# A change to a kernel

A Trainium2 kernel in Tile for eight cores. Each change is traced through the code before it is run; then its result is given, and at the end why.

## The inputs

From the reference program:

~~~python
D_MODEL = 2048
BATCH = 1
SEQ = 256
DEPTH = 1
RET_HEADS = 8
RET_DK = 128
RET_DV = 256
RET_CHUNK = 128
ROPE_BASE = 10000.0
MOBA_HEADS = 16
MOBA_HD = 128
MOBA_BLOCK = 256
MOBA_TOPK = 3
MOBA_Q_CHUNK = 64
D_FF = 5632
CONV_WIDTH = 3
NORM_EPS = 1e-6
GN_EPS = 1e-5
RET_QK_W = RET_HEADS * RET_DK
RET_V_W = RET_HEADS * RET_DV
MOBA_W = MOBA_HEADS * MOBA_HD
IN_SPLITS = (RET_QK_W, RET_QK_W, RET_V_W, RET_V_W, MOBA_W, MOBA_W, MOBA_W, D_MODEL, D_MODEL)
IN_WIDTH = sum(IN_SPLITS)
IN_OFFSETS = [int(o) for o in np.cumsum(IN_SPLITS)[:-1]]
kernel_name = "hybrid_retention_moba_convffn_block"
_drawn_inputs = setup_float32
def setup_float32(seed: int = 0) -> dict:
    key = jax.random.key(0)
    ks = jax.random.split(key, 18)
    f32 = jnp.float32
    L, D = DEPTH, D_MODEL
    def nrm(k, shape, scale):
        return jax.random.normal(k, shape, f32) * scale
    return {
        "x": nrm(ks[0], (BATCH, SEQ, D), 1.0),
        "c": nrm(ks[1], (BATCH, D), 1.0),
        "ada_w": nrm(ks[2], (L, D, 6 * D), 0.01),
        "ada_b": nrm(ks[3], (L, 6 * D), 0.01),
        "mix_norm_pre": 1.0 + nrm(ks[4], (L, D), 0.05),
        "mix_norm_post": 1.0 + nrm(ks[5], (L, D), 0.05),
        "w_in": nrm(ks[6], (L, D, IN_WIDTH), D ** -0.5),
        "ret_w_o": nrm(ks[7], (L, RET_V_W, D), RET_V_W ** -0.5),
        "moba_w_o": nrm(ks[8], (L, MOBA_W, D), MOBA_W ** -0.5),
        "w_out": nrm(ks[9], (L, D, D), D ** -0.5),
        "ffn_norm_pre": 1.0 + nrm(ks[10], (L, D), 0.05),
        "ffn_norm_post": 1.0 + nrm(ks[11], (L, D), 0.05),
        "ffn_w_up": nrm(ks[12], (L, D, 2 * D_FF), D ** -0.5),
        "ffn_conv_w": nrm(ks[13], (L, CONV_WIDTH, 2 * D_FF), CONV_WIDTH ** -0.5),
        "ffn_conv_b": nrm(ks[14], (L, 2 * D_FF), 0.01),
        "ffn_w_down": nrm(ks[15], (L, D_FF, D), D_FF ** -0.5),
    }
def setup_float32(seed=0):
    import zlib
    import numpy as np
    out = dict(_drawn_inputs(seed))
    spreads = {}
    factors = {'ffn_conv_b': 7.379}
    for name, (base, spread) in spreads.items():
        noise = np.random.default_rng([zlib.crc32(name.encode()), seed]).standard_normal(out[name].shape)
        drawn = base * np.exp(spread * noise) if base else spread * noise
        out[name] = __import__('jax').numpy.asarray(drawn.astype(out[name].dtype))
    for name, factor in factors.items():
        out[name] = (out[name] * factor).astype(out[name].dtype)
    return out
def setup_inputs():
    return {k: jnp.asarray(v).astype(jnp.bfloat16) for k, v in setup_float32(0).items()}
~~~

## The kernel

This version passes the check below.

~~~python
import ml_dtypes
import numpy as np
import concourse.bass as bass
from concourse import mybir
BF = mybir.dt.bfloat16
F32 = mybir.dt.float32
ACT = mybir.ActivationFunctionType
ALU = mybir.AluOpType
G = [list(range(8))]
D = 2048
def input_shard_spec():
    return {}
def _tables():
    bf = ml_dtypes.bfloat16
    t = {}
    t["ident"] = np.eye(128, dtype=np.float32).astype(bf)
    inv = 10000.0 ** (-np.arange(64, dtype=np.float64) / 64)
    ang = inv[:, None] * np.arange(256)[None, :]
    cos, sin = np.cos(ang), np.sin(ang)
    t["rope"] = np.stack(
        [np.concatenate([cos, cos], 0), np.concatenate([sin, -sin], 0)], 1
    ).astype(np.float32).astype(bf)
    h = np.arange(8)
    logg = np.log1p(-np.exp2(-5.0 - h))
    j = np.arange(128)[:, None]
    i = np.arange(256)[None, :]
    diff = i - j
    dec = np.where(diff[None] >= 0, np.exp(np.maximum(diff, 0)[None] * logg[:, None, None]), 0.0)
    t["dec"] = (dec * 128 ** -0.5).astype(np.float32).astype(bf)
    q = np.arange(128)[:, None]
    k = np.arange(128)[None, :]
    t["cmask"] = np.where(k <= q, 0.0, -1e30).astype(np.float32).astype(bf)
    t["e16"] = np.tile(np.eye(16, dtype=np.float32), (8, 1)).astype(bf)
    grp = np.tile(np.eye(16, dtype=np.float32), (8, 8)) / 2048
    t["grp"] = grp
    return t
def kernel(tc, ins, outs):
    nc = tc.nc
    out = outs[0]
    T = {n: nc.inline_tensor(a, name="tbl_" + n) for n, a in _tables().items()}
    pid = nc.sync.partition_id()
    pida = nc.scalar.partition_id()
    pidg = nc.gpsimd.partition_id()
    bulk = []
    depth = [4]
    def after(i, j):
        tc.add_manual_dep(
            i.ins, j.ins.name,
            mybir.DependencyInfo(mybir.DependencyClass.Sync, mybir.DependencyReason.DATA), reason="order")
    def in_order(i, j):
        tc.add_manual_dep(
            i.ins, j.ins.name,
            mybir.DependencyInfo(mybir.DependencyClass.NoSync, mybir.DependencyReason.DATA), reason="order")
    def bulk_load(dst, src):
        i = nc.sync.dma_start(out=dst, in_=src)
        if len(bulk) >= depth[0]:
            after(i, bulk[-depth[0]])
        bulk.append(i)
        return i
    def xchg(moves, stream, **kw):
        outs_ = [m[0] for m in moves]
        with tc.collective(replica_groups=G, shared_outs=outs_, sems=1, stream=stream) as cc:
            (recv,) = cc.sems
            inc = 0
            for dst, src, kind, pat in moves:
                inc += cc.remote_dma_broadcast_einops(dst, src, remote_sem=recv, **{kind: pat}, **kw)
            trig = cc.last_trigger
            cc.wait_inc(recv, inc, acquire=outs_)
        return trig
    with (
        tc.sbuf_pool(name="cst", bufs=1) as cst,
        tc.sbuf_pool(name="wp", bufs=1) as wp,
        tc.sbuf_pool(name="big", bufs=1) as big,
        tc.sbuf_pool(name="sm", bufs=1) as sm,
        tc.psum_pool(name="pp", bufs=8) as pp,
        tc.manual_schedule(engines={mybir.EngineType.PE, mybir.EngineType.SP}),
    ):
        def ps(shape, dt=F32, name="ps"):
            return pp.tile(shape, dt, name=name, tag="ps")
        _n = [0]
        def st(shape, dt=F32, bufs=2, tag=None):
            _n[0] += 1
            return sm.tile(shape, dt, name=f"{tag}_{_n[0]}", tag=tag, bufs=bufs)
        def r4(shape, name):
            return big.tile(shape, BF, name=name, tag="r4", bufs=5)
        def wtile(tag="w", shape=(128, 16, 256), bufs=8):
            _n[0] += 1
            return wp.tile(list(shape), BF, name=f"{tag}_{_n[0]}", tag=tag, bufs=bufs)
        def kview(w):
            return w[0].rearrange("(t p) c -> p t c", p=128)
        def load_w(w, col, n=256):
            t = wtile()
            v = kview(w)
            for s in range(0, 16, 4):
                bulk_load(t[:, s:s + 4, :], v[:, s:s + 4, bass.ds(pid * n + col, n)])
            return t
        PC = cst.tile([16, 128], BF, name="PC")
        nc.scalar.dma_start(out=PC[:], in_=ins["c"][0].rearrange("(a b) -> a b", b=128))
        ident = cst.tile([128, 128], BF, name="ident")
        nc.scalar.dma_start(out=ident[:], in_=T["ident"][:])
        P1 = cst.tile([40, 128], BF, name="P1")
        ab = ins["ada_b"][0].rearrange("(s r j b) -> s (r j) b", s=6, r=8, j=2)
        nc.gpsimd.dma_start(out=P1[16:20, :], in_=ab[0:2, bass.ds(pidg * 2, 2), :])
        nc.gpsimd.dma_start(out=P1[20:24, :], in_=ab[3:5, bass.ds(pidg * 2, 2), :])
        nc.gpsimd.dma_start(out=P1[24:40, :], in_=ins["ffn_norm_pre"][0].rearrange("(a b) -> a b", b=128))
        nc.gpsimd.dma_start(out=P1[0:16, :], in_=ins["mix_norm_pre"][0].rearrange("(a b) -> a b", b=128))
        nhalf = cst.tile([128, 1], F32, name="nhalf")
        nc.vector.memset(nhalf[:], -0.5)
        warm = cst.tile([128, 1], F32, name="warm")
        nc.scalar.activation(warm[:], nhalf[:], ACT.Tanh)
        xt = [r4([128, D], f"xt{i}") for i in range(2)]
        def load_x(i):
            for c0 in (0, 1024):
                bulk_load(xt[i][:, c0:c0 + 1024], ins["x"][0, 128 * i:128 * (i + 1), c0:c0 + 1024])
        load_x(0)
        load_x(1)
        w_sc1 = load_w(ins["ada_w"], 2048)
        w_sh1 = load_w(ins["ada_w"], 0)
        w_mq = load_w(ins["w_in"], 6144)
        n_gate = len(bulk)
        w_mk = load_w(ins["w_in"], 8192)
        w_mv = load_w(ins["w_in"], 10240)
        w_rqk = wtile()
        for c0 in (0, 128):
            for k0 in (0, 8):
                bulk_load(w_rqk[:, k0:k0 + 8, c0:c0 + 128],
                          kview(ins["w_in"])[:, k0:k0 + 8, bass.ds(pid * 128 + 8 * c0, 128)])
        w_rv = load_w(ins["w_in"], 2048)
        w_rg = load_w(ins["w_in"], 4096)
        w_ga = load_w(ins["w_in"], 12288)
        w_gb = load_w(ins["w_in"], 14336)
        w_mo = load_w(ins["moba_w_o"], 0)
        w_ro = load_w(ins["ret_w_o"], 0)
        w_out = wtile(shape=(128, 2, D))
        for j in range(2):
            for c0 in (0, 1024):
                bulk_load(w_out[:, j, c0:c0 + 1024],
                          ins["w_out"][0][bass.ds(pid * 256 + 128 * j, 128), c0:c0 + 1024])
        w_g1 = load_w(ins["ada_w"], 2 * 2048)
        w_sc2 = load_w(ins["ada_w"], 4 * 2048)
        w_sh2 = load_w(ins["ada_w"], 3 * 2048)
        n_up = len(bulk)
        vu = kview(ins["ffn_w_up"])
        def load_up(ab_, c0, n, k0, k1):
            _n[0] += 1
            t = wp.tile([128, k1 - k0, n], BF, name=f"wu_{_n[0]}", tag="w", bufs=8)
            step = 1024 // n
            for k in range(k0, k1, step):
                ke = min(k + step, k1)
                bulk_load(t[:, k - k0:ke - k0, :], vu[:, k:ke, bass.ds(pid * 704 + ab_ * 5632 + c0, n)])
            return t
        wu0 = [load_up(ab_, 0, 256, 0, 16) for ab_ in range(2)]
        wu1 = [[None, None], [None, None]]
        for ab_ in range(2):
            for kk, (k0, k1) in enumerate(((0, 9), (9, 16))):
                wu1[ab_][kk] = load_up(ab_, 256, 448, k0, k1)
        w_g2 = load_w(ins["ada_w"], 5 * 2048)
        wd = wp.tile([128, 6, D], BF, name="wd")
        nc.vector.memset(wd[64:128, 5, :], 0.0)
        for t in range(5):
            for c0 in (0, 1024):
                bulk_load(wd[:, t, c0:c0 + 1024], ins["ffn_w_down"][0][bass.ds(pid * 704 + 128 * t, 128), c0:c0 + 1024])
        bulk_load(wd[0:64, 5, :], ins["ffn_w_down"][0][bass.ds(pid * 704 + 640, 64), :])
        ones = cst.tile([128, 128], F32, name="ones")
        nc.vector.memset(ones[:], 1.0)
        def rstd_of(ssq, n, eps):
            v = st([128, 1], tag="rv", bufs=4)
            nc.vector.tensor_scalar(v[:], ssq, 1.0 / n, eps, op0=ALU.mult, op1=ALU.add)
            r = st([128, 1], tag="rr", bufs=6)
            nc.gpsimd.tensor_tensor(r[:], v[:], nhalf[:], op=ALU.pow)
            return r
        pt = ps([128, 64], BF)
        nc.tensor.transpose(pt[:, 0:16], PC[:], ident[0:16, 0:16])
        ct = cst.tile([128, 16], F32, name="ct")
        nc.vector.tensor_copy(ct[:], pt[:, 0:16])
        cth = cst.tile([128, 16], F32, name="cth")
        nc.scalar.activation(cth[:], ct[:], ACT.Tanh, scale=0.5)
        csl = cst.tile([128, 16], F32, name="csl")
        nc.vector.scalar_tensor_tensor(csl[:], cth[:], 1.0, ct[:], op0=ALU.add, op1=ALU.mult)
        c16 = cst.tile([128, 16], BF, name="c16")
        nc.vector.tensor_scalar(c16[:], csl[:], 0.5, None, op0=ALU.mult)
        cpad = cst.tile([128, 16, 32], BF, name="cpad")
        nc.vector.memset(cpad[:], 0.0)
        nc.vector.tensor_scalar(cpad[:, :, 0], csl[:], 0.5, None, op0=ALU.mult)
        def ada_rows(w, eng):
            p = ps([128, 256])
            for k in range(16):
                jj = k % 4
                nc.tensor.matmul(p[32 * jj:32 * jj + 32, :], cpad[:, k, :], w[:, k, :],
                                 start=(k < 4), stop=(k >= 12), tile_position=(0, 32 * jj))
            r = st([128, 256], tag="t256", bufs=10)
            if eng == "v":
                nc.vector.tensor_copy(r[:], p[:])
            else:
                nc.scalar.copy(r[:], p[:])
            return r
        uT = big.tile([128, 16, 256], BF, name="uT", tag="u8", bufs=1)
        pxs = [ps([128, 4, 256], BF) for _ in range(4)]
        def x_hat(i):
            s4 = st([128, 4], tag="xss", bufs=2)
            xh = r4([128, D], f"xh{i}")
            for c in range(2):
                b = 1024 * c
                nc.scalar.activation(xh[:, b:b + 512], xt[i][:, b:b + 512], ACT.Square, accum_out=s4[:, 2 * c:2 * c + 1])
                nc.vector.scalar_tensor_tensor(
                    xh[:, b + 512:b + 1024], xt[i][:, b + 512:b + 1024], 1.0, xt[i][:, b + 512:b + 1024],
                    op0=ALU.mult, op1=ALU.mult, accum_out=s4[:, 2 * c + 1:2 * c + 2])
            ss = st([128, 1], tag="xs1", bufs=2)
            nc.vector.reduce_sum(ss[:], s4[:], axis=mybir.AxisListType.X)
            r = rstd_of(ss[:], D, 1e-6)
            for b in (0, 1024):
                nc.vector.tensor_scalar(xh[:, b:b + 1024], xt[i][:, b:b + 1024], r[:], None, op0=ALU.mult)
            for k in range(16):
                nc.tensor.transpose(pxs[k // 4][:, k % 4, 128 * i:128 * i + 128], xh[:, 128 * k:128 * k + 128], ident[:])
        pm = ps([128, 4])
        def ada_cols(w, o, k0, k1, pm=pm):
            for k in range(k0, k1):
                for j_ in range(2):
                    nc.tensor.matmul(pm[:, o + j_:o + j_ + 1], w[:, k, 128 * j_:128 * j_ + 128], c16[:, k:k + 1],
                                     start=(k + o + j_ == 0), stop=(k + o + j_ == 18))
        zw = cst.tile([128, 512], BF, name="zw")
        nc.vector.memset(zw[:], 0.0)
        def warm_pe(n):
            p = ps([128, 512])
            for _ in range(n):
                nc.tensor.matmul(p[:], zw[:, 0:128], zw[:], start=True, stop=True)
        warm_pe(11)
        x_hat(0)
        ada_cols(w_sc1, 0, 0, 8)
        x_hat(1)
        ada_cols(w_sc1, 0, 8, 16)
        nc.tensor.transpose(pt[:, 24:64], P1[:], ident[0:40, 0:40])
        p1t = cst.tile([128, 40], F32, name="p1t")
        nc.vector.tensor_copy(p1t[:], pt[:, 24:64])
        ada_cols(w_sh1, 2, 0, 8)
        ada_cols(w_sh1, 2, 8, 16)
        warm_pe(5)
        def cols_of(dst, r):
            for j_ in range(2):
                nc.tensor.matmul(dst[:, j_:j_ + 1], r[:, 128 * j_:128 * j_ + 128], ones[:, 0:1], start=True, stop=True)
        mod1 = cst.tile([128, 4], F32, name="mod1")
        nc.vector.tensor_tensor(mod1[:, 0:2], pm[:, 0:2], p1t[:, 18:20], op=ALU.add)
        m1 = nc.vector.tensor_tensor(mod1[:, 2:4], pm[:, 2:4], p1t[:, 16:18], op=ALU.add)
        after(bulk[n_gate - 1], m1)
        ev1 = cst.tile([128, 8, 4], F32, name="ev1")
        xchg([(ev1[:], mod1[:], "repeat", "R p f -> S p R f")], "m")
        a1 = cst.tile([128, 16], F32, name="a1")
        sh1 = cst.tile([128, 16], F32, name="sh1")
        nc.vector.scalar_tensor_tensor(
            a1[:].rearrange("p (r j) -> p r j", j=2), ev1[:, :, 0:2], 1.0,
            p1t[:, 0:16].rearrange("p (r j) -> p r j", j=2), op0=ALU.add, op1=ALU.mult)
        nc.vector.tensor_copy(sh1[:].rearrange("p (r j) -> p r j", j=2), ev1[:, :, 2:4])
        for k in range(16):
            src = pxs[k // 4][:, k % 4, :]
            if k % 5 in (1, 3):
                nc.scalar.activation(uT[:, k, :], src, ACT.Identity, scale=a1[:, k:k + 1], bias=sh1[:, k:k + 1])
            else:
                nc.vector.tensor_scalar(uT[:, k, :], src, a1[:, k:k + 1], sh1[:, k:k + 1], op0=ALU.mult, op1=ALU.add)
        def table_load(out, in_):
            after(nc.gpsimd.dma_start(out=out, in_=in_), m1)
        rope = cst.tile([128, 2, 256], BF, name="rope")
        table_load(out=rope[:], in_=T["rope"][:])
        cmask = cst.tile([128, 128], BF, name="cmask")
        table_load(out=cmask[:], in_=T["cmask"][:])
        dec = cst.tile([128, 256], BF, name="dec")
        table_load(out=dec[:], in_=T["dec"][bass.ds(pidg, 1), :, :].rearrange("o p f -> p (o f)"))
        e16 = cst.tile([128, 16], BF, name="e16")
        table_load(out=e16[:], in_=T["e16"][:])
        grp = cst.tile([128, 128], F32, name="grp")
        table_load(out=grp[:], in_=T["grp"][:])
        rowb = cst.tile([16, 4, 256], BF, name="rowb")
        for n_, (nm, off) in enumerate((
                ("ada_b", 2 * 2048), ("mix_norm_post", 0), ("ada_b", 5 * 2048), ("ffn_norm_post", 0))):
            table_load(
                out=rowb[:, n_, :],
                in_=ins[nm][0:1][:, bass.ds(pidg * 256 + off, 256)].to_broadcast([16, 256]))
        xs = []
        for h in range(2):
            t = cst.tile([128, 256], BF, name=f"xs{h}")
            table_load(
                out=t[:], in_=ins["x"][0][bass.ds(pidg * 16 + 128 * h, 16), :].rearrange("a (c f) -> c a f", c=8))
            xs.append(t)
        P2 = cst.tile([44, 128], BF, name="P2")
        for w in range(3):
            for h in range(2):
                r0 = (w * 2 + h) * 5
                table_load(
                    out=P2[r0:r0 + 5, :],
                    in_=ins["ffn_conv_w"][0, w][bass.ds(pidg * 704 + h * 5632, 640)].rearrange("(a b) -> a b", b=128))
                table_load(
                    out=P2[40 + w:41 + w, 64 * h:64 * h + 64],
                    in_=ins["ffn_conv_w"][0, w:w + 1][:, bass.ds(pidg * 704 + h * 5632 + 640, 64)])
        for h in range(2):
            table_load(
                out=P2[30 + 5 * h:35 + 5 * h, :],
                in_=ins["ffn_conv_b"][0][bass.ds(pidg * 704 + h * 5632, 640)].rearrange("(a b) -> a b", b=128))
            table_load(
                out=P2[43:44, 64 * h:64 * h + 64],
                in_=ins["ffn_conv_b"][0:1][:, bass.ds(pidg * 704 + h * 5632 + 640, 64)])
        sel = cst.tile([128, 2, 32], BF, name="sel")
        nc.gpsimd.memset(sel[:], 0.0)
        for c in range(2):
            nc.gpsimd.tensor_copy(sel[:, c, 16 * c:16 * c + 16], e16[:])
        def projT(w, c0):
            p = ps([128, 256])
            for k in range(16):
                nc.tensor.matmul(p[:], w[:, k, c0:c0 + 128], uT[:, k, :], start=(k == 0), stop=(k == 15))
            return p
        def projN(w, i):
            p = ps([128, 256])
            for k in range(16):
                nc.tensor.matmul(p[:], uT[:, k, 128 * i:128 * i + 128], w[:, k, :], start=(k == 0), stop=(k == 15))
            return p
        mqT = big.tile([128, 2, 256], BF, name="mqT")
        mkT = big.tile([128, 2, 256], BF, name="mkT")
        mv = big.tile([128, 2, 256], BF, name="mv")
        o_m = big.tile([128, 2, 256], BF, name="o_m")
        sc = 128 ** -0.5
        def moba_s(hh, qi):
            n = 128 * (qi + 1)
            s = ps([128, n])
            nc.tensor.matmul(s[:], mqT[:, hh, 128 * qi:128 * qi + 128], mkT[:, hh, 0:n], start=True, stop=False)
            nc.tensor.matmul(s[:, n - 128:n], ident[:], cmask[:], start=False, stop=True)
            mx = st([128, 1], tag="mx", bufs=2)
            nc.vector.reduce_max(mx[:], s[:], axis=mybir.AxisListType.X)
            nmx = st([128, 1], tag="nmx", bufs=2)
            nc.vector.tensor_scalar(nmx[:], mx[:], -sc, None, op0=ALU.mult)
            p = st([128, 256], BF, tag="pp", bufs=2)
            sm_ = st([128, 1], tag="psm", bufs=2)
            nc.scalar.activation(p[:, 0:n], s[:], ACT.Exp, scale=sc, bias=nmx[:], accum_out=sm_[:])
            ri = st([128, 1], tag="ri", bufs=2)
            nc.vector.reciprocal(ri[:], sm_[:])
            pn = st([128, 256], BF, tag="pn", bufs=4)
            nc.vector.tensor_scalar(pn[:, 0:n], p[:, 0:n], ri[:], None, op0=ALU.mult)
            return pn
        def moba_t(qi, pn):
            pT = ps([128, 2, 128], BF)
            for kb in range(qi + 1):
                nc.tensor.transpose(pT[:, kb, :], pn[:, 128 * kb:128 * kb + 128], ident[:])
            pTs = st([128, 2, 128], BF, tag="pTs", bufs=4)
            nc.scalar.copy(pTs[:, 0:qi + 1, :], pT[:, 0:qi + 1, :])
            return pTs
        def moba_o(hh, qi, pTs):
            o = ps([128, 128])
            for kb in range(qi + 1):
                nc.tensor.matmul(o[:], mv[:, kb, 128 * hh:128 * hh + 128], pTs[:, kb, :], start=(kb == 0), stop=(kb == qi))
            nc.scalar.copy(o_m[:, hh, 128 * qi:128 * qi + 128], o[:])
        def rope_of(p, dst):
            t1 = st([128, 256], tag="t256", bufs=10)
            t2 = st([128, 256], tag="t256", bufs=10)
            nc.vector.tensor_tensor(t1[:], p[:], rope[:, 0, :], op=ALU.mult)
            nc.vector.tensor_tensor(t2[0:64, :], p[64:128, :], rope[64:128, 1, :], op=ALU.mult)
            nc.vector.tensor_tensor(t2[64:128, :], p[0:64, :], rope[0:64, 1, :], op=ALU.mult)
            nc.vector.tensor_tensor(dst, t1[:], t2[:], op=ALU.add)
        rqT = big.tile([128, 256], BF, name="rqT")
        rkT = big.tile([128, 256], BF, name="rkT")
        rv = big.tile([128, 2, 256], BF, name="rv")
        rg = big.tile([128, 2, 256], BF, name="rg")
        pq = [ps([128, 256]) for _ in range(2)]
        for k in range(16):
            for hh in range(2):
                nc.tensor.matmul(pq[hh][:], w_mq[:, k, 128 * hh:128 * hh + 128], uT[:, k, :], start=(k == 0), stop=(k == 15))
        for hh in range(2):
            nc.scalar.copy(mqT[:, hh, :], pq[hh][:])
        for hh in range(2):
            nc.vector.tensor_copy(mkT[:, hh, :], projT(w_mk, 128 * hh)[:])
        nc.scalar.copy(mv[:, 0, :], projN(w_mv, 0)[:])
        pn = {}
        pn[0, 0] = moba_s(0, 0)
        pn[1, 0] = moba_s(1, 0)
        nc.scalar.copy(mv[:, 1, :], projN(w_mv, 1)[:])
        pn[0, 1] = moba_s(0, 1)
        pn[1, 1] = moba_s(1, 1)
        rope_of(projT(w_rqk, 0), rqT[:])
        pts = {}
        pts[0, 0] = moba_t(0, pn[0, 0])
        pts[1, 0] = moba_t(0, pn[1, 0])
        rope_of(projT(w_rqk, 128), rkT[:])
        pts[0, 1] = moba_t(1, pn[0, 1])
        pts[1, 1] = moba_t(1, pn[1, 1])
        moba_o(0, 0, pts[0, 0])
        moba_o(1, 0, pts[1, 0])
        nc.scalar.copy(rv[:, 0, :], projN(w_rv, 0)[:])
        moba_o(0, 1, pts[0, 1])
        moba_o(1, 1, pts[1, 1])
        om_all = big.tile([128, 8, 2, 256], BF, name="om_all")
        xchg([(om_all[:], o_m[:], "repeat", "R p j t -> S p R j t")], "m")
        nc.scalar.copy(rv[:, 1, :], projN(w_rv, 1)[:])
        sT0 = big.tile([128, 256], BF, name="sT0")
        sT1 = big.tile([128, 128], BF, name="sT1")
        p = ps([128, 256])
        nc.tensor.matmul(p[:], rkT[:, 0:128], rqT[:], start=True, stop=True)
        nc.vector.tensor_tensor(sT0[:], p[:], dec[:], op=ALU.mult)
        p = ps([128, 128])
        nc.tensor.matmul(p[:], rkT[:, 128:256], rqT[:, 128:256], start=True, stop=True)
        nc.vector.tensor_tensor(sT1[:], p[:], dec[:, 0:128], op=ALU.mult)
        for i in range(2):
            p = projN(w_rg, i)
            th = st([128, 256], tag="t256", bufs=10)
            nc.scalar.activation(th[:], p[:], ACT.Tanh, scale=0.5)
            nc.vector.scalar_tensor_tensor(rg[:, i, :], th[:], 1.0, p[:], op0=ALU.add, op1=ALU.mult)
        o_r = big.tile([128, 2, 256], BF, name="o_r")
        ogs = []
        for i in range(2):
            o = ps([128, 256])
            nc.tensor.matmul(o[:], sT0[:, 128 * i:128 * i + 128], rv[:, 0, :], start=True, stop=(i == 0))
            if i:
                nc.tensor.matmul(o[:], sT1[:], rv[:, 1, :], start=False, stop=True)
            bs = st([128, 6], tag="bs", bufs=2)
            nc.vector.bn_stats(bs[:], o[:])
            mv_ = st([128, 2], tag="mvv", bufs=2)
            nc.vector.bn_aggr(mv_[:], bs[:])
            r = rstd_of(mv_[:, 1:2], 1, 1e-5)
            rh = st([128, 1], tag="rh", bufs=2)
            nc.vector.tensor_scalar(rh[:], r[:], 0.5, None, op0=ALU.mult)
            oc = st([128, 256], tag="t256", bufs=10)
            nc.vector.tensor_scalar(oc[:], o[:], mv_[:, 0:1], rh[:], op0=ALU.subtract, op1=ALU.mult)
            og = st([128, 256], BF, tag="og", bufs=2)
            nc.vector.tensor_tensor(og[:], oc[:], rg[:, i, :], op=ALU.mult)
            ogs.append(og)
        sg = [big.tile([128, 2, 256], BF, name=nm) for nm in ("sa", "sb")]
        def gate_proj(q, j):
            p = projT((w_ga, w_gb)[q], 128 * j)
            th = st([128, 256], BF, tag="gth", bufs=2)
            nc.scalar.activation(th[:], p[:], ACT.Tanh, scale=0.5)
            nc.vector.tensor_scalar(sg[q][:, j, :], th[:], 0.5, 0.5, op0=ALU.mult, op1=ALU.add)
        gate_proj(0, 0)
        gate_proj(0, 1)
        for i in range(2):
            tp = ps([128, 2, 128], BF)
            for e in range(2):
                nc.tensor.transpose(tp[:, e, :], ogs[i][:, 128 * e:128 * e + 128], ident[:])
            nc.scalar.copy(o_r[:, :, 128 * i:128 * i + 128], tp[:])
        or_all = big.tile([128, 8, 2, 256], BF, name="or_all")
        xchg([(or_all[:], o_r[:], "repeat", "R p j t -> S p R j t")], "a")
        gate_proj(1, 0)
        gate_proj(1, 1)
        pt2 = ps([128, 44], BF)
        nc.tensor.transpose(pt2[:], P2[:], ident[0:44, 0:44])
        p2t = cst.tile([128, 44], F32, name="p2t")
        nc.vector.tensor_copy(p2t[:], pt2[:])
        cwb = cst.tile([128, 4, 11], F32, name="cwb")
        for w in range(4):
            src = p2t[:, 10 * w:10 + 10 * w]
            nc.vector.tensor_copy(cwb[:, w, 0:5], src[:, 0:5])
            nc.vector.tensor_scalar(cwb[:, w, 5:10], src[:, 5:10], 0.5, None, op0=ALU.mult)
            nc.vector.tensor_copy(cwb[0:64, w, 10:11], p2t[0:64, 40 + w:41 + w])
            nc.vector.tensor_scalar(cwb[64:128, w, 10:11], p2t[64:128, 40 + w:41 + w], 0.5, None, op0=ALU.mult)
        def grow(rows, dst, bi):
            p = ps([128, 256])
            nc.tensor.matmul(p[0:16, :], ones[:, 0:16], rows[:], start=True, stop=True)
            t = st([128, 256], tag="t256", bufs=10)
            nc.vector.scalar_tensor_tensor(t[0:16, :], p[0:16, :], 1.0, rowb[:, bi, :], op0=ALU.add, op1=ALU.add)
            return nc.vector.tensor_tensor(dst, t[0:16, :], rowb[:, bi + 1, :], op=ALU.mult)
        g1r = cst.tile([16, 256], F32, name="g1r")
        G1 = cst.tile([128, 256], F32, name="G1")
        g2r = cst.tile([16, 256], F32, name="g2r")
        G2 = cst.tile([128, 256], F32, name="G2")
        m2s = {}
        def mo(h, j):
            hs = slice(128 * h, 128 * h + 128)
            pm_ = ps([128, 128])
            for k in range(16):
                nc.tensor.matmul(pm_[:], w_mo[:, k, 128 * j:128 * j + 128], om_all[:, k // 2, k % 2, hs],
                                 start=(k == 0), stop=(k == 15))
            m2 = st([128, 128], tag="t128", bufs=8)
            nc.vector.tensor_tensor(m2[:], pm_[:], sg[1][:, j, hs], op=ALU.mult)
            m2s[h, j] = m2
        mg = [big.tile([128, 2, 128], BF, name=f"mg{h}") for h in range(2)]
        def ro(h, j, mid=None):
            hs = slice(128 * h, 128 * h + 128)
            pr = ps([128, 128])
            for k in range(16):
                nc.tensor.matmul(pr[:], w_ro[:, k, 128 * j:128 * j + 128], or_all[:, k // 2, k % 2, hs],
                                 start=(k == 0), stop=(k == 15))
                if k == 8 and mid:
                    mid()
            m1 = st([128, 128], tag="t128", bufs=8)
            nc.vector.tensor_tensor(m1[:], pr[:], sg[0][:, j, hs], op=ALU.mult)
            nc.vector.tensor_tensor(mg[h][:, j, :], m1[:], m2s[h, j][:], op=ALU.add)
        last_evac, last_trig = [None], [None]
        def rows_out(stat, wt, kn, nm, stream, mid=None, acts=(1, 3)):
            yp = r4([128, D], f"yp{nm}")
            for n_ in range(4):
                p = ps([128, 512])
                for k in range(kn):
                    nc.tensor.matmul(p[:], stat(k), wt[:, k, 512 * n_:512 * n_ + 512], start=(k == 0), stop=(k == kn - 1))
                if n_ in acts:
                    e_ = nc.scalar.copy(yp[:, 512 * n_:512 * n_ + 512], p[:])
                else:
                    e_ = nc.vector.tensor_copy(yp[:, 512 * n_:512 * n_ + 512], p[:])
                last_evac[0] = e_
                if mid and n_ in mid:
                    mid[n_]()
            rec = r4([128, D], f"rec{nm}")
            last_trig[0] = xchg([(rec[:], yp[:], "rearrange", "R (S a) f -> S (R a) f")], stream)
            return rec
        def sum_rows(rec):
            y = ps([128, 256])
            for e in range(2):
                for q in range(4):
                    c = 2 * q + e
                    nc.tensor.matmul(y[32 * q:32 * q + 32, :], sel[:, e, :], rec[:, 256 * c:256 * c + 256],
                                     start=(e == 0), stop=(e == 1), tile_position=(0, 32 * q))
            return y
        def rstd_rows(y, dep=None, dve=None):
            scr = st([128, 256], BF, tag="scr3", bufs=4)
            sy = st([128, 1], tag="sy", bufs=2)
            nc.scalar.activation(scr[:], y[:], ACT.Square, accum_out=sy[:])
            pg = ps([128, 1])
            nc.tensor.matmul(pg[:], grp[:], sy[:], start=True, stop=True)
            v = st([128, 1], tag="rv", bufs=4)
            rv_ = nc.vector.tensor_scalar(v[:], pg[:], 1e-6, None, op0=ALU.add)
            if dve:
                in_order(rv_, dve)
            r = st([128, 1], tag="rr", bufs=6)
            pw = nc.gpsimd.tensor_tensor(r[:], v[:], nhalf[:], op=ALU.pow)
            if dep:
                in_order(pw, dep)
            return r
        zall = big.tile([128, 2, 8, 16, 16], BF, name="zall", tag="u8", bufs=1)
        x1r, ys, t2 = [None, None], [None, None], [None, None]
        x1_op, g_op = {}, {}
        def resid(h, dep=None, dve=None):
            r = rstd_rows(ys[h], dep, dve)
            g = st([128, 256], tag="t256", bufs=10)
            g_op[h] = nc.vector.tensor_tensor(g[:], ys[h][:], G1[:], op=ALU.mult)
            x1_ = cst.tile([128, 256], F32, name=f"x1r{h}")
            x1_op[h] = nc.vector.scalar_tensor_tensor(x1_[:], g[:], r[:], xs[h][:], op0=ALU.mult, op1=ALU.add)
            x1r[h] = x1_
        r2s, z_evac = {}, {}
        def u2a(h, dep=None):
            r2s[h] = rstd_rows(x1r[h], dep)
        def u2b(h):
            r2 = r2s[h]
            xn = st([128, 256], BF, tag="xn", bufs=2)
            nc.vector.tensor_scalar(xn[:], x1r[h][:], r2[:], None, op0=ALU.mult)
            tp = ps([128, 2, 128], BF)
            for j in range(2):
                nc.tensor.transpose(tp[:, j, :], xn[:, 128 * j:128 * j + 128], ident[:])
            z = st([128, 8, 2, 16], BF, tag="z", bufs=2)
            zt = st([128, 2, 8, 16], tag="t256", bufs=10)
            def per_feature(v):
                return v[:].rearrange("p (c j) -> p j c", j=2).unsqueeze(3).to_broadcast([128, 2, 8, 16])
            nc.vector.tensor_tensor(zt[:], tp[:].rearrange("p j (c a) -> p j c a", c=8), per_feature(a2), op=ALU.mult)
            z_evac[h] = nc.vector.tensor_tensor(z[:].rearrange("p c j a -> p j c a"), zt[:], per_feature(sh2), op=ALU.add)
            last_trig[0] = xchg([(zall[:, h].rearrange("p r k a -> p r (k a)"), z[:].rearrange("p c j a -> p (c j a)"),
                   "repeat", "R p f -> S p R f")], "ab"[h])
        rec1 = [None, None]
        mo(0, 0)
        mo(0, 1)
        ro(0, 0)
        ro(0, 1)
        mo(1, 0)
        rec1[0] = rows_out(lambda k: mg[0][:, k, :], w_out, 2, "w0", "a")
        after(bulk[n_up - 6], last_evac[0])
        mo(1, 1)
        r_g1 = ada_rows(w_g1, "v")
        def g1_out():
            after(bulk[n_up - 2], grow(r_g1, g1r[:], 0))
            xchg([(G1[:], g1r[:], "repeat", "R a f -> S (R a) f")], "m")
        ro(1, 0, g1_out)
        ys[0] = sum_rows(rec1[0])
        ro(1, 1, lambda: resid(0))
        rec1[1] = rows_out(lambda k: mg[1][:, k, :], w_out, 2, "w1", "b", acts=(0, 1, 2))
        in_order(last_evac[0], x1_op[0])
        after(bulk[n_up + 2], last_evac[0])
        pm2 = ps([128, 4])
        warm_pe(2)
        u2a(0, last_trig[0])
        ada_cols(w_sc2, 0, 0, 16, pm2)
        ada_cols(w_sh2, 2, 0, 16, pm2)
        warm_pe(2)
        mod2 = cst.tile([128, 4], F32, name="mod2")
        nc.vector.tensor_tensor(mod2[:, 0:2], pm2[:, 0:2], p1t[:, 22:24], op=ALU.add)
        nc.vector.tensor_tensor(mod2[:, 2:4], pm2[:, 2:4], p1t[:, 20:22], op=ALU.add)
        ev2 = cst.tile([128, 8, 4], F32, name="ev2")
        xchg([(ev2[:], mod2[:], "repeat", "R p f -> S p R f")], "m")
        a2 = cst.tile([128, 16], F32, name="a2")
        sh2 = cst.tile([128, 16], F32, name="sh2")
        nc.vector.scalar_tensor_tensor(
            a2[:].rearrange("p (r j) -> p r j", j=2), ev2[:, :, 0:2], 1.0,
            p1t[:, 24:40].rearrange("p (r j) -> p r j", j=2), op0=ALU.add, op1=ALU.mult)
        sh2_op = nc.vector.tensor_copy(sh2[:].rearrange("p (r j) -> p r j", j=2), ev2[:, :, 2:4])
        u2b(0)
        after(bulk[n_up + 4], z_evac[0])
        warm_pe(3)
        ys[1] = sum_rows(rec1[1])
        warm_pe(2)
        resid(1, last_trig[0], z_evac[0])
        in_order(g_op[1], z_evac[0])
        warm_pe(4)
        u2a(1)
        gT = big.tile([128, 6, 256], BF, name="gT")
        nc.vector.memset(gT[64:128, 5, :], 0.0)
        hb = []
        for g in range(11):
            t = big.tile([128, 258], BF, name=f"hb{g}")
            nc.vector.memset(t[:, 0:2], 0.0)
            hb.append(t)
        def w_of(ab_, j, k):
            if j < 2:
                return wu0[ab_][:, k, 128 * j:128 * j + 128]
            kk, kr = (0, k) if k < 9 else (1, k - 9)
            n = 128 if j < 5 else 64
            return wu1[ab_][kk][:, kr, 128 * (j - 2):128 * (j - 2) + n]
        def up(g, t0, n):
            p = ps([128, n])
            for k in range(16):
                rhs = zall[:, t0 // 128, :, k, :] if n == 128 else zall[:, :, :, k, :]
                if g == 10:
                    for e in range(2):
                        nc.tensor.matmul(p[64 * e:64 * e + 64, :], w_of(e, 5, k), rhs,
                                         start=(k == 0), stop=(k == 15), tile_position=(0, 64 * e))
                else:
                    nc.tensor.matmul(p[:], w_of(g // 5, g % 5, k), rhs, start=(k == 0), stop=(k == 15))
            o0 = 2 + t0
            nc.scalar.copy(hb[g][:, o0:o0 + n], p[:])
            c1 = st([128, 256], tag="t256", bufs=10)
            nc.scalar.activation(c1[:, 0:n], p[:], ACT.Identity, scale=cwb[:, 2, g:g + 1], bias=cwb[:, 3, g:g + 1])
            c2 = st([128, 256], tag="t256", bufs=10)
            nc.vector.scalar_tensor_tensor(c2[:, 0:n], hb[g][:, o0 - 1:o0 + n - 1], cwb[:, 1, g:g + 1], c1[:, 0:n],
                                           op0=ALU.mult, op1=ALU.add)
            c3 = st([128, 256], tag="c3", bufs=4)
            nc.vector.scalar_tensor_tensor(c3[:, 0:n], hb[g][:, o0 - 2:o0 + n - 2], cwb[:, 0, g:g + 1], c2[:, 0:n],
                                           op0=ALU.mult, op1=ALU.add)
            return c3
        gas = {}
        def up_a(j, t0, n):
            ca = up(j if j < 5 else 10, t0, n)
            m = 128 if j < 5 else 64
            th = st([128, 256], tag="t256", bufs=10)
            nc.scalar.activation(th[0:m, 0:n], ca[0:m, 0:n], ACT.Tanh, scale=0.5)
            g_ = st([128, 256], tag="fga", bufs=4)
            nc.vector.scalar_tensor_tensor(g_[0:m, 0:n], th[0:m, 0:n], 1.0, ca[0:m, 0:n], op0=ALU.add, op1=ALU.mult)
            gas[j, t0] = (g_, ca)
        def up_b(j, t0, n):
            g_, ca = gas[j, t0]
            if j < 5:
                cb_ = up(5 + j, t0, n)
                m = 128
            else:
                m = 64
                cb_ = st([128, 256], tag="t256", bufs=10)
                nc.scalar.copy(cb_[0:64, 0:n], ca[64:128, 0:n])
            nc.vector.tensor_tensor(gT[0:m, j, t0:t0 + n], g_[0:m, 0:n], cb_[0:m, 0:n], op=ALU.mult)
        up_a(0, 0, 128)
        u2b(1)
        up_a(1, 0, 128)
        up_b(0, 0, 128)
        up_b(1, 0, 128)
        up_a(0, 128, 128)
        up_a(1, 128, 128)
        up_b(0, 128, 128)
        up_b(1, 128, 128)
        for j in (2, 3, 4):
            up_a(j, 0, 256)
        r_g2 = ada_rows(w_g2, "s")
        up_a(5, 0, 256)
        up_b(5, 0, 256)
        grow(r_g2, g2r[:], 2)
        xchg([(G2[:], g2r[:], "repeat", "R a f -> S (R a) f")], "m")
        for j in (2, 3, 4):
            up_b(j, 0, 256)
        rec2 = [None, None]
        fy, fr = [None, None], [None, None]
        def fin_a(h):
            fy[h] = sum_rows(rec2[h])
        def fin_b(h):
            fr[h] = rstd_rows(fy[h])
            y, r = fy[h], fr[h]
            g = st([128, 256], tag="t256", bufs=10)
            nc.vector.tensor_tensor(g[:], y[:], G2[:], op=ALU.mult)
            fin = st([128, 256], BF, tag="fin", bufs=2)
            nc.vector.scalar_tensor_tensor(fin[:], g[:], r[:], x1r[h][:], op0=ALU.mult, op1=ALU.add)
            fall = r4([128, D], f"fall{h}")
            xchg([(fall[:], fin[:], "repeat", "R (c a) f -> S (R a) (c f)")], "ab"[h], sizes={"c": 8})
            nc.sync.dma_start(out=out[0, 128 * h:128 * h + 128, :], in_=fall[:])
        rec2[0] = rows_out(lambda k: gT[:, k, 0:128], wd, 6, "d0", "a")
        rec2[1] = rows_out(lambda k: gT[:, k, 128:256], wd, 6, "d1", "b",
                           mid={1: lambda: fin_a(0), 2: lambda: fin_b(0)})
        fin_a(1)
        fin_b(1)
~~~

## The check

Each version is built for the chip and then run in the instruction-level simulator with its race detector on. The run must end, and the outputs must be finite and agree with the reference within bounds. A version can fail by a data race, a semaphore race, a deadlock, NaN or inf, wrong values, a read of memory that it has not written, or a refusal by the build. The simulator fills memory that was never written with NaN and refuses most reads of bytes that still belong to an earlier tile. Tile gives a tile its slot at its first write; tiles of one tag take their slots in the order in which the code first writes them, while other ready work may be reordered; a deadlock over slots is found when the kernel is built.

## Change 1, to the kernel above

~~~diff
--- before.py
+++ after.py
@@ -154,13 +154,13 @@
         for ab_ in range(2):
             for kk, (k0, k1) in enumerate(((0, 9), (9, 16))):
                 wu1[ab_][kk] = load_up(ab_, 256, 448, k0, k1)
-        w_g2 = load_w(ins["ada_w"], 5 * 2048)
         wd = wp.tile([128, 6, D], BF, name="wd")
         nc.vector.memset(wd[64:128, 5, :], 0.0)
         for t in range(5):
             for c0 in (0, 1024):
                 bulk_load(wd[:, t, c0:c0 + 1024], ins["ffn_w_down"][0][bass.ds(pid * 704 + 128 * t, 128), c0:c0 + 1024])
         bulk_load(wd[0:64, 5, :], ins["ffn_w_down"][0][bass.ds(pid * 704 + 640, 64), :])
+        w_g2 = load_w(ins["ada_w"], 5 * 2048)
         ones = cst.tile([128, 128], F32, name="ones")
         nc.vector.memset(ones[:], 1.0)
         def rstd_of(ssq, n, eps):
@@ -485,13 +485,13 @@
                 p = ps([128, 512])
                 for k in range(kn):
                     nc.tensor.matmul(p[:], stat(k), wt[:, k, 512 * n_:512 * n_ + 512], start=(k == 0), stop=(k == kn - 1))
+                    if mid and (n_, k) in mid:
+                        mid[n_, k]()
                 if n_ in acts:
                     e_ = nc.scalar.copy(yp[:, 512 * n_:512 * n_ + 512], p[:])
                 else:
                     e_ = nc.vector.tensor_copy(yp[:, 512 * n_:512 * n_ + 512], p[:])
                 last_evac[0] = e_
-                if mid and n_ in mid:
-                    mid[n_]()
             rec = r4([128, D], f"rec{nm}")
             last_trig[0] = xchg([(rec[:], yp[:], "rearrange", "R (S a) f -> S (R a) f")], stream)
             return rec
@@ -564,16 +564,14 @@
         ro(1, 1, lambda: resid(0))
         rec1[1] = rows_out(lambda k: mg[1][:, k, :], w_out, 2, "w1", "b", acts=(0, 1, 2))
         in_order(last_evac[0], x1_op[0])
-        after(bulk[n_up + 2], last_evac[0])
         pm2 = ps([128, 4])
         warm_pe(2)
         u2a(0, last_trig[0])
         ada_cols(w_sc2, 0, 0, 16, pm2)
         ada_cols(w_sh2, 2, 0, 16, pm2)
-        warm_pe(2)
         mod2 = cst.tile([128, 4], F32, name="mod2")
         nc.vector.tensor_tensor(mod2[:, 0:2], pm2[:, 0:2], p1t[:, 22:24], op=ALU.add)
-        nc.vector.tensor_tensor(mod2[:, 2:4], pm2[:, 2:4], p1t[:, 20:22], op=ALU.add)
+        after(bulk[n_up + 2], nc.vector.tensor_tensor(mod2[:, 2:4], pm2[:, 2:4], p1t[:, 20:22], op=ALU.add))
         ev2 = cst.tile([128, 8, 4], F32, name="ev2")
         xchg([(ev2[:], mod2[:], "repeat", "R p f -> S p R f")], "m")
         a2 = cst.tile([128, 16], F32, name="a2")
@@ -584,7 +582,7 @@
         sh2_op = nc.vector.tensor_copy(sh2[:].rearrange("p (r j) -> p r j", j=2), ev2[:, :, 2:4])
         u2b(0)
         after(bulk[n_up + 4], z_evac[0])
-        warm_pe(3)
+        warm_pe(1)
         ys[1] = sum_rows(rec1[1])
         warm_pe(2)
         resid(1, last_trig[0], z_evac[0])
@@ -604,6 +602,7 @@
             kk, kr = (0, k) if k < 9 else (1, k - 9)
             n = 128 if j < 5 else 64
             return wu1[ab_][kk][:, kr, 128 * (j - 2):128 * (j - 2) + n]
+        conv_op = {}
         def up(g, t0, n):
             p = ps([128, n])
             for k in range(16):
@@ -619,7 +618,7 @@
             c1 = st([128, 256], tag="t256", bufs=10)
             nc.scalar.activation(c1[:, 0:n], p[:], ACT.Identity, scale=cwb[:, 2, g:g + 1], bias=cwb[:, 3, g:g + 1])
             c2 = st([128, 256], tag="t256", bufs=10)
-            nc.vector.scalar_tensor_tensor(c2[:, 0:n], hb[g][:, o0 - 1:o0 + n - 1], cwb[:, 1, g:g + 1], c1[:, 0:n],
+            conv_op[g, t0] = nc.vector.scalar_tensor_tensor(c2[:, 0:n], hb[g][:, o0 - 1:o0 + n - 1], cwb[:, 1, g:g + 1], c1[:, 0:n],
                                            op0=ALU.mult, op1=ALU.add)
             c3 = st([128, 256], tag="c3", bufs=4)
             nc.vector.scalar_tensor_tensor(c3[:, 0:n], hb[g][:, o0 - 2:o0 + n - 2], cwb[:, 0, g:g + 1], c2[:, 0:n],
@@ -646,6 +645,7 @@
             nc.vector.tensor_tensor(gT[0:m, j, t0:t0 + n], g_[0:m, 0:n], cb_[0:m, 0:n], op=ALU.mult)
         up_a(0, 0, 128)
         u2b(1)
+        in_order(conv_op[0, 0], z_evac[1])
         up_a(1, 0, 128)
         up_b(0, 0, 128)
         up_b(1, 0, 128)
@@ -655,11 +655,8 @@
         up_b(1, 128, 128)
         for j in (2, 3, 4):
             up_a(j, 0, 256)
-        r_g2 = ada_rows(w_g2, "s")
         up_a(5, 0, 256)
         up_b(5, 0, 256)
-        grow(r_g2, g2r[:], 2)
-        xchg([(G2[:], g2r[:], "repeat", "R a f -> S (R a) f")], "m")
         for j in (2, 3, 4):
             up_b(j, 0, 256)
         rec2 = [None, None]
@@ -676,8 +673,14 @@
             fall = r4([128, D], f"fall{h}")
             xchg([(fall[:], fin[:], "repeat", "R (c a) f -> S (R a) (c f)")], "ab"[h], sizes={"c": 8})
             nc.sync.dma_start(out=out[0, 128 * h:128 * h + 128, :], in_=fall[:])
-        rec2[0] = rows_out(lambda k: gT[:, k, 0:128], wd, 6, "d0", "a")
+        def g2_rows():
+            r_g2[0] = ada_rows(w_g2, "s")
+        def g2_out():
+            grow(r_g2[0], g2r[:], 2)
+            xchg([(G2[:], g2r[:], "repeat", "R a f -> S (R a) f")], "m")
+        r_g2 = [None]
+        rec2[0] = rows_out(lambda k: gT[:, k, 0:128], wd, 6, "d0", "a", mid={(2, 5): g2_rows, (3, 2): g2_out})
         rec2[1] = rows_out(lambda k: gT[:, k, 128:256], wd, 6, "d1", "b",
-                           mid={1: lambda: fin_a(0), 2: lambda: fin_b(0)})
+                           mid={(1, 5): lambda: fin_a(0), (2, 3): lambda: fin_b(0)})
         fin_a(1)
         fin_b(1)
~~~

### Trace

1. The hunks in order.
 - `load_w(ins["ada_w"], 5 * 2048)` moves behind the `wd` loads: tag "w", `bulk` order, SP queue.
 - `rows_out`: the `mid` hook moves inside the k loop and is keyed `(n_, k)`: PSUM tag "ps".
 - `bulk[n_up + 2]` now waits on the second `mod2` add; one `warm_pe(2)` goes.
 - `warm_pe(3)` becomes `warm_pe(1)`.
 - `conv_op[g, t0]` keeps the instruction that writes `c2` (tag "t256").
 - `in_order(conv_op[0, 0], z_evac[1])`: a new edge, with both ends on VectorE.
 - `ada_rows(w_g2)`, `grow` and the `G2` exchange leave the up section.
 - They come back as `g2_rows` and `g2_out` at (2,5) and (3,2) of "d0". "d1" gets hooks at (1,5) and (2,3).

2. Load order. After `n_up`, `wu0` gives 4+4 transfers, indices n_up to n_up+7. `wu1` has step 1024//448 = 2: k 0..9 gives 5 and k 9..16 gives 4, twice, so n_up+8 to n_up+25. `wd` is then n_up+26 to n_up+36, and `w_g2` n_up+37 to n_up+40. Every index named in an `after` outside `bulk_load` lies at n_up+4 or below, so none of these changes its meaning. Among tag "w" tiles `w_g2` is still number 23: numbers 1 to 16 end with `w_sh2`, 17 and 18 are `wu0`, 19 to 22 are `wu1`. Its predecessor in rotation is number 15, `w_sc2`, last read by `ada_cols(w_sc2, 0, 0, 16, pm2)`. `wd` has its own slot, and its `memset` covers `wd[64:128, 5, :]` while the last load covers `wd[0:64, 5, :]`, so the two are disjoint. This closes.

3. Does the moved gate on `bulk[n_up + 2]` make a cycle? SP is scheduled by hand, so everything behind that transfer waits as well. The add needs `pm2`, hence the matmuls over `w_sc2` and `w_sh2`, transfers n_up-8 to n_up-1, all ahead on SP. The two gates among them wait on `last_evac[0]` of "w0" and on the `grow` of g1, both ahead of `pm2` on PE. PE work before `pm2` reads `w_mo`, `w_ro`, `w_out` and `w_g1`, again loaded earlier. The next gate, `after(bulk[n_up + 4], z_evac[0])`, needs `mod2` and its exchange and no later load. No cycle arises here.

4. Fewer `warm_pe` calls. Each takes one "ps" tile and nothing reads it. The results in `pm2`, `tp` and `y` do not depend on them. With fewer tiles the rotation shifts by two, but the tiles around that point (`pm2`, `tp`, `ys[1]`, `pg`) are released by VectorE or ScalarE reads: `ys[1]` by `g_op[1]`, `pm2` by the `mod2` adds. `g_op[1]` waits on `z_evac[0]`, which needs a PE transpose that stands earlier. `ys[1]` is live beside few other banks out of eight. Closed.

5. Which way does the new edge point? `in_order(i, j)` calls `tc.add_manual_dep(i.ins, j.ins.name, ...)`, the same form as `after`. In `after(bulk[n_gate - 1], m1)` the transfer is the one held back until `m1`, and in `in_order(last_evac[0], x1_op[0])` the evacuation follows `x1_op[0]`. So the first argument waits for the second. The new line makes the write of `c2` in `up(0, 0, 128)` wait for `z_evac[1]`. The code writes that `c2` in `up_a(0, 0, 128)`, before `u2b(1)`: the edge runs against code order, whereas the passing `in_order` edges hold a later instruction behind an earlier one.

6. A backward edge is no fault by itself, because VectorE is not in the `manual_schedule` set and may be reordered. What does `z_evac[1]` need? It is the `tensor_tensor` add that reads `zt`, and `zt` is written by the multiply just above it. That needs `tp`, written by PE transposes after the 16 matmuls of `up(0, 0, 128)`. PE goes on without `c2`: `up_a(1, 0, 128)` comes later and the matmuls before take only `zall` and `wu0`. `xn` needs `r2s[1]`, already issued. The data alone closes no loop.

7. Now the slots. The printed tiles are `c2 = st([128, 256], tag="t256", bufs=10)` and, in `u2b`, `zt = st([128, 2, 8, 16], tag="t256", bufs=10)`. They share one tag. Code order of first writes in tag "t256" at this place is:
 - `c1` by the ScalarE `activation` in `up(0, 0, 128)`;
 - `c2` by `conv_op[0, 0]`;
 - `th` by the `Tanh` in `up_a(0, 0, 128)`, which reads `c3`, which reads `c2`;
 - `zt` by the multiply in `u2b(1)`.
 The check says that tiles of one tag are first written in the order in which the code writes them. So `zt` cannot get its first write before `c2` and `th` have theirs.

8. The chain: `conv_op[0, 0]` waits for `z_evac[1]` (manual edge); `z_evac[1]` reads `zt`, so it waits for the multiply; the multiply is the first write of `zt` and stands behind the first writes of `c2` and `th`; the first write of `c2` is `conv_op[0, 0]`. The cycle has four links. Does a free slot break it? Ten slots exist and several are free, but the order rule concerns first writes, not only occupancy. Is `conv_op[0, 0]` really the first write? `conv_op` is keyed by `(g, t0)`; `up_a(0, 0, 128)` calls `up(0, 0, 128)`, and the key is not set again before the edge is made. The only write of that `c2` is the captured instruction. Could `zt` of half 1 have been written earlier? `st` makes a new tile per call, and `u2b(0)` wrote another one. The cycle therefore stands.

9. Compare the `z_evac[0]` uses: `in_order(g_op[1], z_evac[0])` also joins two "t256" tiles, `g` and `zt`, but there `zt` is first in code and `g` second, so slot order and edge agree. Only the new edge opposes the slot order.

10. The remaining places. In "d0", (2,5) follows the last matmul of its group (`kn` is 6), and `ada_rows` writes another "ps" tile. (3,2) lies inside an open group, but `grow` writes its own bank, and the Trainium skill's PSUM page limits a `first_mm` clear to the bank and quadrants written. `r_g2 = [None]` is bound before `rows_out` runs, `g2_rows` fills it at n_ = 2, and `g2_out` reads it at n_ = 3. `G2` is written by its exchange before `fin_b(0)` in "d1" reads it. `fin_a(0)` at (1,5) sets `fy[0]` before (2,3), and `pg` in `rstd_rows` takes a separate bank while the n_ = 2 group is open. These close.

11. Weighing: values, PSUM groups and load gates hold. One fault remains, independent of timing: the edge from `conv_op[0, 0]` to `z_evac[1]` opposes the order of `c2` and `zt` in tag "t256". The forecast is that the build finds a deadlock over slots. The remaining doubt is whether the scheduler would let `zt` overtake `c2` while slots are free, which the stated ordering speaks against.

Verdict before the run: it deadlocks (chance of passing: 14 in 100).

### Result

The version deadlocked.

~~~text
concourse.bass_interp.DeadlockException: Deadlock detected!
Core 0, ins I-1439, InstTensorScalarPtr from kernel.py::621 deadlocked waiting for instruction I-1454, InstTensorTensor from kernel.py::546 to start in instruction I-1439
Core 0, ins I-1441, InstTensorScalarPtr from kernel.py::624 deadlocked waiting for instruction I-1439, InstTensorScalarPtr from kernel.py::621 to complete in instruction I-1441
Core 0, ins I-1443, InstActivation from kernel.py::632 deadlocked waiting for instruction I-1441, InstTensorScalarPtr from kernel.py::624 to complete in instruction I-1443
Core 0, ins I-1443, InstActivation from kernel.py::632 deadlocked waiting for instruction I-1439, InstTensorScalarPtr from kernel.py::621 to start in instruction I-1443
Core 0, ins I-1445, InstTensorScalarPtr from kernel.py::634 deadlocked waiting for instruction I-1441, InstTensorScalarPtr from kernel.py::624 to complete in instruction I-1445
Core 0, ins I-1445, InstTensorScalarPtr from kernel.py::634 deadlocked waiting for instruction I-1443, InstActivation from kernel.py::632 to complete in instruction I-1445
Core 0, ins I-1453, InstTensorTensor from kernel.py::545 deadlocked waiting for instruction I-1443, InstActivation from kernel.py::632 to start in instruction I-1453
Core 0, ins I-1454, InstTensorTensor from kernel.py::546 deadlocked waiting for instruction I-1453, InstTensorTensor from kernel.py::545 to complete in instruction I-1454
Core 0, ins I-1457, InstRemoteDMABroadcastHostgenTriggerAnt from kernel.py::66 deadlocked waiting for instruction I-1454, InstTensorTensor from kernel.py::546 to complete in instruction I-1457
Core 0, ins I-1458, InstRemoteWa
~~~

## Trying a fix

Steps 7 and 8 found this fault. I-1439 at 621 is `conv_op[0, 0]`, held for I-1454 at 546, `z_evac[1]`. I-1453 at 545 first writes `zt` and waits for I-1443, the `Tanh` writing `th`. A repair must take `zt` out of tag "t256" and keep the edge.

~~~diff
--- before.py
+++ after.py
@@ -540,5 +540,5 @@
                 nc.tensor.transpose(tp[:, j, :], xn[:, 128 * j:128 * j + 128], ident[:])
             z = st([128, 8, 2, 16], BF, tag="z", bufs=2)
-            zt = st([128, 2, 8, 16], tag="t256", bufs=10)
+            zt = st([128, 2, 8, 16], tag="zt", bufs=1)
             def per_feature(v):
                 return v[:].rearrange("p (c j) -> p j c", j=2).unsqueeze(3).to_broadcast([128, 2, 8, 16])
~~~

In tag "zt" the second tile follows only the first, whose last reader is `z_evac[0]`; the transposes behind `tp` need no `c2`. `z_evac[1]` can then run ahead of `conv_op[0, 0]`. One buffer adds 1 KiB per partition; the printed tiles, summed with padding, come to about 204 KiB and become about 205 of 208. The remaining risk is that total, or a fault in the moved hooks that the deadlock hid; both look small. Chance of passing: 86 in 100.

The patched version passed the check.

The run confirms that `zt` in tag "zt" lets the edge and the moved hooks stand together; nothing ran on a chip. This cures the fault and keeps the whole change, for 1 KiB per partition. `bufs=1` asks for no new order, since the second `zt` depends on `g_op[1]`, which already waits for `z_evac[0]`. The cause's "must take `zt` out of tag "t256"" is too strong: code order with `zt` before `c2` would also agree with the edge.

## Why change 1 failed

The check states the deciding rule: tiles of one tag are first written in the order in which the code writes them. Before the change, no edge held `c2` behind `z_evac[1]`, so `zt` could follow `c2` and `th` in "t256". The data alone has no loop, since `zt` needs only `tp` and `a2`.

On a chip. The build stops while the instructions are being ordered, so no program exists and nothing reaches a chip.

The trace in hindsight. Step 8 decided it, building on steps 5 and 7.

Step 4 is false where it says "the rotation shifts by two": `warm_pe(n)` takes one tile per call, whatever n is. One call goes, and `warm_pe(3)` to `warm_pe(1)` still takes one tile, so the shift is one.

The result settles step 11's doubt: `zt` did not overtake `th`. The gates and moved hooks examined in steps 3 and 10 stand unchanged in the patched version, which passed.

To carry over. When a manual edge makes an earlier-coded instruction wait for a later-coded one, list the tiles first written by the held instruction and by whatever depends on it, and the tiles first written by the awaited instruction and its producers. Check whether the two lists share a tag: the tag's first-write order can close a cycle that the data does not have.
